# A change to a kernel

A Trainium2 kernel in Tile. Each change is traced through the code before it is run; then its result is given, and at the end why.

## The inputs

From the reference program:

~~~python
D_MODEL = 1024
BATCH = 1
SEQ = 256
DEPTH = 1
PLE_DIM = 256
EPS = 1e-6
SSD_HEADS = 16
SSD_HEAD_DIM = 64
SSD_INNER = SSD_HEADS * SSD_HEAD_DIM
SSD_GROUPS = 2
SSD_STATE = 64
SSD_CONV = 4
SSD_CHUNK = 128
SSD_CONV_CH = SSD_INNER + 2 * SSD_GROUPS * SSD_STATE
ATT_HEADS = 16
ATT_HEAD_DIM = 64
ATT_INNER = ATT_HEADS * ATT_HEAD_DIM
MOBA_BLOCK = 256
MOBA_TOPK = 3
MOBA_QCHUNK = 16
ROPE_THETA = 10000.0
IN_SPLITS = (SSD_INNER, SSD_CONV_CH, SSD_HEADS, ATT_INNER, ATT_INNER, ATT_INNER, D_MODEL, D_MODEL)
IN_WIDTH = 7440
N_GROUPS = 4
EXPERTS_PER_GROUP = 8
TOPK_IN_GROUP = 2
D_EXPERT = 256
kernel_name = "hybrid_ssd_moba_hiermoe_block"
~~~

The reference program's inputs, by name, type and shape:

~~~text
x: float32 [1, 256, 1024]
p: float32 [1, 1, 256, 256]
positions: int32 [1, 256]
attn_norm_w: float32 [1, 1024]
w_in: float32 [1, 1024, 7440]
conv_w: float32 [1, 4, 1280]
conv_b: float32 [1, 1280]
dt_bias: float32 [1, 16]
a_log: float32 [1, 16]
d_skip: float32 [1, 16]
ssd_norm_w: float32 [1, 1024]
w_ssd_out: float32 [1, 1024, 1024]
w_attn_out: float32 [1, 1024, 1024]
w_out: float32 [1, 1024, 1024]
moe_norm_w: float32 [1, 1024]
w_router_group: float32 [1, 1024, 4]
b_router_group: float32 [1, 4]
w_router_expert: float32 [1, 1024, 32]
b_router_expert: float32 [1, 32]
w_exp_gate: float32 [1, 4, 8, 1024, 256]
w_exp_up: float32 [1, 4, 8, 1024, 256]
w_exp_down: float32 [1, 4, 8, 256, 1024]
ple_norm_w: float32 [1, 1024]
w_ple: float32 [1, 256, 1024]
w_ple_gate: float32 [1, 1024, 1024]
final_norm_w: float32 [1024]
~~~

## The kernel

This version passes the check below. Parts that the changes do not touch are left out, as marked.

~~~python
from collections import deque
import numpy as np
import concourse.bass as bass
import concourse.tile as tile
from concourse import mybir
from concourse.bass import ds
F32 = mybir.dt.float32
F32R = mybir.dt.float32r
BF16 = mybir.dt.bfloat16
I32 = mybir.dt.int32
U32 = mybir.dt.uint32
AF = mybir.ActivationFunctionType
OP = mybir.AluOpType
AX = mybir.AxisListType
ET = mybir.EngineType
PSUM = bass.MemoryType.PSUM
DRAM = bass.MemoryType.DRAM
P = 128
D = 1024
S = 256
NT = S // P
NK = D // P
NE = 32
CAP = 32
NROUND = S // CAP
MAXOV = 16
EPS = 1e-6
NPAGE = 23
NQUART = 6
BIG = -1.0e30
MAGIC = 12582912.0
IN_CHUNKS = (
    [("bc", 2048, 256), ("x0", 1024, 512), ("x1", 1536, 512)]
    + [("t0", 2304, 464)]
    + [(f"t{i}", 2304 + 464 + 448 * (i - 1), 448) for i in range(1, 6)]
    + [("t6", 5008, 384)]
    + [("z0", 0, 512), ("z1", 512, 512)]
    + [("gs0", 5392, 512), ("gs1", 5904, 512), ("ga0", 6416, 512), ("ga1", 6928, 512)]
)
CST = {}
_o = 0
for _n, _w in (("ident", 128), ("tris", 128), ("ones", 128), ("slot1", 32), ("io32", 32), ("gid", 32), ("io16", 16),
               ("eid", 1), ("r32", 8)):
    CST[_n] = (_o, _w)
    _o += _w
CSTW = _o
CSA = {}
_o = 0
for _n, _w in (("triu", 128), ("zero", 128), ("cmask", 128), ("invf", 32)):
    CSA[_n] = (_o, _w)
    _o += _w
CSAW = _o
PAR = {}
_o = 0
for _n, _w in (("cw", 40), ("cb", 10), ("anw", 8), ("snw", 8), ("mnw", 8), ("pnw", 8), ("dskip", 8), ("alog", 16),
               ("dtb", 16), ("br", 36)):
    PAR[_n] = (_o, _w)
    _o += _w
PARW = _o
def two_over_pi_parts():
    from fractions import Fraction
    two_pi = Fraction("6.28318530717958647692528676655900576839433879875021164194988918461563281257241799725606965")
    r = 1 / two_pi
    parts = []
    e = -2
    for _ in range(6):
        q = Fraction(2) ** (e - 11)
        n = r // q
        parts.append(float(n * q))
        r -= n * q
        e -= 11
    return parts
def split_row_blocks(w, cols):
    out = []
    for c0, cw in cols:
        for h in range(2):
            out.append(w[h * 512:(h + 1) * 512, c0:c0 + cw].reshape(4, P, cw).transpose(1, 0, 2).reshape(-1))
    return np.concatenate(out)
def feature_cols(v):
    return v.reshape(-1, P).T
def lay_out(a):
# ... lines 82 to 85 left out
    def put(n, v):
        m, d = (CST, c) if n in CST else (CSA, ca)
        d[:, m[n][0]:m[n][0] + m[n][1]] = v
    put("ident", np.eye(P))
    put("triu", i[:, None] <= i[None, :])
    put("tris", i[:, None] < i[None, :])
# ... lines 92 to 98 left out
    put("eid", i[:, None])
    put("r32", CAP * np.arange(1, 9))
    f = lambda n: np.asarray(a[n])[0]
    par = np.concatenate([
        np.concatenate([feature_cols(f("conv_w")[t]) for t in range(4)], axis=1),
        feature_cols(f("conv_b")),
        feature_cols(f("attn_norm_w")),
        feature_cols(f("ssd_norm_w")),
        f("moe_norm_w").reshape(P, NK),
        feature_cols(f("ple_norm_w")),
        feature_cols(np.repeat(f("d_skip"), 64)),
        np.broadcast_to(f("a_log"), (P, 16)),
        np.broadcast_to(f("dt_bias"), (P, 16)),
        np.broadcast_to(np.concatenate([f("b_router_group"), f("b_router_expert")]), (P, 36)),
    ], axis=1)
    wr = np.concatenate([f("w_router_group"), f("w_router_expert")], axis=1)
    return {
        "cst": c,
        "csa": ca,
        "par": np.ascontiguousarray(par),
        "x": np.asarray(a["x"])[0],
        "p": np.asarray(a["p"])[0, 0],
        "pos": np.ascontiguousarray(np.asarray(a["positions"])[0].reshape(NT, P).T),
        "fnw": np.asarray(a["final_norm_w"])[None],
        "wr": wr.reshape(P, NK, 36),
        "w_in": split_row_blocks(f("w_in"), [(c0, cw) for _, c0, cw in IN_CHUNKS]),
        "w_so": split_row_blocks(f("w_ssd_out"), half),
        "w_ao": split_row_blocks(f("w_attn_out"), half),
        "w_o": split_row_blocks(f("w_out"), half),
        "w_pg": split_row_blocks(f("w_ple_gate"), half),
        "w_ple": f("w_ple"),
        "w_g": f("w_exp_gate").reshape(NE, D, 256),
        "w_u": f("w_exp_up").reshape(NE, D, 256),
        "w_d": f("w_exp_down").reshape(NE, 256, D),
    }
def build(tc, nc, A, out):
    from contextlib import ExitStack
    with ExitStack() as ctx:
        ctx.enter_context(tc.manual_schedule(engines={ET.SP}))
        emit(ctx, tc, nc, A, out)
def emit(ctx, tc, nc, A, out):
    V, SC, PE, G, SP = nc.vector, nc.scalar, nc.tensor, nc.gpsimd, nc.sync
    kp = ctx.enter_context(tc.tile_pool(name="keep", bufs=1))
    sm = ctx.enter_context(tc.tile_pool(name="small", bufs=2))
    pgp = ctx.enter_context(tc.tile_pool(name="pages", bufs=NPAGE))
    qp = ctx.enter_context(tc.tile_pool(name="quarter", bufs=NQUART))
    psp = ctx.enter_context(tc.tile_pool(name="psum", bufs=1, space=PSUM))
    drp = ctx.enter_context(tc.tile_pool(name="dram", bufs=1, space=DRAM))
    def pg(shape, name, dt=F32):
        return pgp.tile([P] + shape, dt, tag="pg", name=name)
    def qt(shape, name, dt=F32):
        return qp.tile([P] + shape, dt, tag="qt", name=name)
    def acc(shape, name):
        return psp.tile([P] + shape, F32, tag="acc", name=name, bufs=2)
    def ps1(shape, name, parts=P, dt=F32):
        return psp.tile([parts] + shape, dt, tag="s", name=name, bufs=2)
    def ps2(shape, name, parts=P, dt=F32):
        return psp.tile([parts] + shape, dt, tag="pt", name=name, bufs=1)
    def ps3(shape, name, parts=P):
        return psp.tile([parts] + shape, F32, tag="o", name=name, bufs=1)
    mm = lambda o, l, r, start, stop: PE.matmul(o, l, r, start=start, stop=stop, skip_group_check=True)
    cst = kp.tile([P, CSTW], F32, name="cst")
    par = kp.tile([P, PARW], F32, name="par")
    C = lambda n: cst[:, CST[n][0]:CST[n][0] + CST[n][1]]
    R = lambda n: par[:, PAR[n][0]:PAR[n][0] + PAR[n][1]]
    x_sb = pg([NT, D], "x_sb")
    early = pg([2048], "early")
    E_ = lambda n: early[:, CSA[n][0]:CSA[n][0] + CSA[n][1]]
    eo = [CSAW]
    def et(shape, parts=P):
        n = int(np.prod(shape))
        a = early[0:parts, eo[0]:eo[0] + n]
        eo[0] += n
        assert eo[0] <= 2048
        if len(shape) == 1:
            return a
        names = "abcd"[:len(shape)]
        return a.rearrange(f"p ({' '.join(names)}) -> p {' '.join(names)}", **dict(zip(names, shape)))
    SP.dma_start(x_sb[:, 0, :], A["x"][0:P, :])
    SP.dma_start(par, A["par"])
    SP.dma_start(x_sb[:, 1, :], A["x"][P:2 * P, :])
    SP.dma_start(cst, A["cst"])
    ident = C("ident")
    blocks = []
    off = 0
    for n, c0, cw in IN_CHUNKS:
        for h in range(2):
            blocks.append((n, h, "w_in", off, cw))
            off += P * 4 * cw
    for src in ("w_so", "w_ao"):
        for c in range(2):
            for h in range(2):
                blocks.append((f"{src}{c}", h, src, (c * 2 + h) * P * 2048, 512))
# ... lines 192 to 195 left out
    def w_load(b):
        n, h, src, off, cw = blocks[b]
        t = pg([4, cw], f"wr{b}")
        raws[b] = t
        ap = bass.AP(tensor=A[src].tensor, offset=A[src].offset + off, ap=[[4 * cw, P], [1, 4 * cw]])
        SP.dma_start(t.rearrange("p k c -> p (k c)"), ap)
    def split(hi, lo, src, pieces):
        n = src.shape[1]
        st = n // pieces
        for i in range(pieces):
            s = slice(i * st, (i + 1) * st)
            SC.copy(hi[:, s], src[:, s])
            V.tensor_tensor(lo[:, s], src[:, s], hi[:, s].bitcast(F32), op=OP.subtract)
    def w_split(b):
        cw = blocks[b][4]
        hi, lo = pg([4, cw], f"wh{b}", F32R), pg([4, cw], f"wl{b}", F32R)
        his[b], los[b] = hi, lo
        split(hi, lo, raws.pop(b), 4 if b < 2 else 2)
    w_load(0)
    w_load(1)
    pos_i = kp.tile([P, NT], I32, name="pos_i")
    SP.dma_start(pos_i, A["pos"])
    SP.dma_start(early[:, 0:CSAW], A["csa"])
    mhalf = kp.tile([P, 4], F32, name="mhalf")
    G.memset(mhalf, -0.5)
    def rms_inv(ss, n, scale, eps, name):
        v = sm.tile([P, n], F32, name="v" + name, tag="rv")
        r = sm.tile([P, n], F32, name="r" + name, tag="rr")
        V.tensor_scalar(v, ss, scale, eps, op0=OP.mult, op1=OP.add)
        G.tensor_tensor(r, v, mhalf[:, 0:n], op=OP.pow)
        return r
    hT_hi, hT_lo = pg([NK, S], "hT_hi", F32R), pg([NK, S], "hT_lo", F32R)
    xn = pg([NT, D], "xn")
    for t in range(NT):
        ss = sm.tile([P, 1], F32, name=f"ss{t}", tag="ss")
        if t == 0:
            SC.activation(xn[:, t, :], x_sb[:, t, :], AF.Square, accum_out=ss)
        else:
            V.scalar_tensor_tensor(xn[:, t, :], x_sb[:, t, :], 1.0, x_sb[:, t, :], op0=OP.mult, op1=OP.mult,
                                   accum_out=ss)
        inv = rms_inv(ss, 1, 1.0 / D, EPS, f"a{t}")
        V.tensor_scalar(xn[:, t, :], x_sb[:, t, :], inv, None, op0=OP.mult)
        for j in range(2):
            pt = ps1([4, P], f"hTp{t}{j}")
            for k4 in range(4):
                k = 4 * j + k4
                ts_ = slice(t * P, (t + 1) * P)
                PE.transpose(pt[:, k4, :], xn[:, t, k * P:(k + 1) * P], ident)
                SC.activation(hT_hi[:, k, ts_], pt[:, k4, :], AF.Copy, scale=R("anw")[:, k:k + 1])
                V.scalar_tensor_tensor(hT_lo[:, k, ts_], pt[:, k4, :], R("anw")[:, k:k + 1],
                                       hT_hi[:, k, ts_].bitcast(F32), op0=OP.mult, op1=OP.subtract)
    xn = None
    cwh = et([50])
    V.tensor_scalar(cwh, par[:, 0:50], 0.5, None, op0=OP.mult)
    CW = lambda tap, f: cwh[:, tap * 10 + f:tap * 10 + f + 1]
    CB = lambda f: cwh[:, 40 + f:41 + f]
    trig = {}
    def emit_trig():
        W2 = NT * 32
        posf = sm.tile([P, NT], F32, name="posf", tag="posf")
        V.tensor_copy(posf, pos_i)
        ang = sm.tile([P, W2], F32, name="ang", tag="ang")
        for t in range(NT):
            V.tensor_scalar(ang[:, t * 32:(t + 1) * 32], E_("invf"), posf[:, t:t + 1], None, op0=OP.mult)
        a1 = sm.tile([P, W2], F32R, name="ang1", tag="ang1")
        V.tensor_copy(a1, ang)
        a2 = sm.tile([P, W2], F32, name="ang2", tag="ang2")
        V.tensor_tensor(a2, ang, a1.bitcast(F32), op=OP.subtract)
        fr = et([W2])
        pr = sm.tile([P, W2], F32, name="pr", tag="pr")
        rd = sm.tile([P, W2], F32, name="rd", tag="rd")
        first = True
        parts = two_over_pi_parts()
        for part in parts:
            for src in (a1.bitcast(F32), a2):
                V.tensor_scalar(pr, src, part, None, op0=OP.mult)
                V.tensor_scalar(rd, pr, MAGIC, MAGIC, op0=OP.add, op1=OP.subtract)
                if first:
                    V.tensor_tensor(fr, pr, rd, op=OP.subtract)
                    first = False
                else:
                    V.tensor_tensor(pr, pr, rd, op=OP.subtract)
                    V.tensor_tensor(fr, fr, pr, op=OP.add)
        cs = et([NT, 64])
        sn = et([NT, 64])
        for dst, sh in ((cs, 0.25), (sn, 0.0)):
            q = sm.tile([P, W2], F32, name=f"q{sh}", tag="pr")
            r2 = sm.tile([P, W2], F32, name=f"rq{sh}", tag="rd")
            V.tensor_scalar(q, fr, sh, None, op0=OP.add)
            V.tensor_scalar(r2, q, MAGIC, MAGIC, op0=OP.add, op1=OP.subtract)
            V.tensor_tensor(q, q, r2, op=OP.subtract)
            V.tensor_scalar(q, q, 0.4999999, -0.4999999, op0=OP.min, op1=OP.max)
            SC.activation(dst[:, :, 32:64], q.rearrange("p (t f) -> p t f", t=NT), AF.Sin, scale=2.0 * np.pi)
        V.tensor_copy(cs[:, :, 0:32], cs[:, :, 32:64])
        V.tensor_scalar(sn[:, :, 0:32], sn[:, :, 32:64], -1.0, None, op0=OP.mult)
        trig["cs"], trig["sn"] = cs, sn
    emit_trig()
    T = {}
    def fm_chunk(b0, nf, rhs_hi, rhs_lo, name):
        ps = acc([nf, S], "ps_" + name)
        for h in range(2):
            ensure(b0 + h)
            hi, lo = his[b0 + h], los[b0 + h]
            for k4 in range(4):
                k = 4 * h + k4
                for f in range(nf):
                    fs = slice(f * P, (f + 1) * P)
                    st = k == 0 and f % 2 == 0
                    mm(ps[:, f, :], hi[:, k4, fs], rhs_hi[:, k, :], st, False)
                    mm(ps[:, f, :], hi[:, k4, fs], rhs_lo[:, k, :], False, False)
                    mm(ps[:, f, :], lo[:, k4, fs], rhs_hi[:, k, :], False, k == NK - 1)
                yield
            his.pop(b0 + h), los.pop(b0 + h)
        T[name] = ps
    def tm_chunk(b0, cw, name):
        ps = acc([NT, 512], "ps_" + name)
        for h in range(2):
            ensure(b0 + h)
            hi, lo = his[b0 + h], los[b0 + h]
            for k4 in range(4):
                k = 4 * h + k4
                for t in range(NT):
                    ts_ = slice(t * P, (t + 1) * P)
                    o = ps[:, t, 0:cw]
                    mm(o, hT_hi[:, k, ts_], hi[:, k4, :], k == 0, False)
                    mm(o, hT_hi[:, k, ts_], lo[:, k4, :], False, False)
                    mm(o, hT_lo[:, k, ts_], hi[:, k4, :], False, k == NK - 1)
                yield
            his.pop(b0 + h), los.pop(b0 + h)
        T[name] = ps
    loaded, splitted = [2], [0]
    def ensure(b):
        while splitted[0] <= min(b + 1, len(blocks) - 1):
            while loaded[0] <= min(splitted[0] + 1, len(blocks) - 1):
                w_load(loaded[0])
                loaded[0] += 1
            w_split(splitted[0])
            splitted[0] += 1
    def conv_silu(ps, raw, u, f0, nf, name):
        SC.copy(raw, ps)
        for f in range(nf):
            SC.activation(u[:, f, :], ps[:, f, :], AF.Identity, scale=CW(3, f0 + f), bias=CB(f0 + f))
        for f in range(nf):
            for d in (1, 2, 3):
                V.scalar_tensor_tensor(u[:, f, d:S], raw[:, f, 0:S - d], CW(3 - d, f0 + f), u[:, f, d:S],
                                       op0=OP.mult, op1=OP.add)
        SC.activation(raw, u, AF.Tanh)
        V.scalar_tensor_tensor(u, raw, 1.0, u, op0=OP.add, op1=OP.mult)
    def ev_bc():
        ssd_s = pg([4, 512], "ssd_s")
        T["ssd_s"] = ssd_s
        raw = ssd_s[:, 0].rearrange("p (f s) -> p f s", f=2)
        T["bc"] = ssd_s[:, 1].rearrange("p (f s) -> p f s", f=2)
        conv_silu(T.pop("ps_bc"), raw, T["bc"], 8, 2, "bc")
    def ev_x(c):
        if c == 0:
            T["xraw"] = pg([NK, S], "xraw")
            T["xs"] = pg([NK, S], "xsT")
        s = slice(4 * c, 4 * c + 4)
        conv_silu(T.pop(f"ps_x{c}"), T["xraw"][:, s], T["xs"][:, s], 4 * c, 4, f"x{c}")
        if c == 1:
            T.pop("xraw")
    def ev_t(i):
        ps = T.pop(f"ps_t{i}")
        cw = IN_CHUNKS[3 + i][2]
        a = 0
        if i == 0:
            V.tensor_tensor(T["dtv"], ps[:, :, 0:16], R("dtb")[:, None, :].to_broadcast([P, NT, 16]), op=OP.add)
            a = 16
        g = 448 * i
        while a < cw:
            w = g // D
            if w not in T:
                T[w] = pg([NT, D], f"qkv{w}")
            n = min(cw - a, D - g % D)
            SC.copy(T[w][:, :, g % D:g % D + n], ps[:, :, a:a + n])
            a += n
            g += n
    def ev_z(c):
        ps = T.pop(f"ps_z{c}")
        if c == 0:
            T["gz"] = pg([NK, S], "gz")
        g = T["gz"][:, 4 * c:4 * c + 4]
        SC.activation(g, ps, AF.Tanh, scale=0.5)
        V.scalar_tensor_tensor(g, g, 1.0, ps, op0=OP.add, op1=OP.mult)
    def ev_g(n, c):
        ps = T.pop(f"ps_{n}{c}")
        if c == 0:
            T["t" + n] = pg([NK, S], "t" + n)
        SC.activation(T["t" + n][:, 4 * c:4 * c + 4], ps, AF.Tanh, scale=0.5)
# ... lines 386 to 408 left out
    def ssd():
# ... lines 410 to 428 left out
        scr = drp.tile([16, NT, P], F32, name="scr")
        SC.dma_start(scr, acT)
        LT = []
# ... lines 432 to 445 left out
        pb = ps2([P], "btok")
        PE.transpose(pb, bc[:, 0, 0:P], ident)
        btok = et([P])
        SC.copy(btok, pb)
# ... lines 450 to 452 left out
        for c in range(NT):
            for j in range(2):
                px = ps1([4, P], f"xtok{c}{j}")
                for f in range(4):
                    PE.transpose(px[:, f, :], xs[:, 4 * j + f, c * P:(c + 1) * P], ident)
                V.tensor_tensor(Xdt[:, c, 512 * j:512 * j + 512].rearrange("p (h d) -> p h d", d=64),
                                px.rearrange("p f (a d) -> p (f a) d", d=64),
                                dt[:, c, 8 * j:8 * j + 8, None].to_broadcast([P, 8, 64]), op=OP.mult)
                yield
        XC = pg([NT, D], "XC")
# ... lines 463 to 506 left out
    def ssd_norm():
# ... lines 508 to 518 left out
        sc_ = sm.tile([P, 4], F32, name="ssqc", bufs=1)
# ... lines 520 to 524 left out
        for j in range(4):
            PE.transpose(pib[:, j, :], inv[:, j:j + 1].to_broadcast([P, P]), ident)
        hi, lo = pg([NK, S], "yn_hi", F32R), pg([NK, S], "yn_lo", F32R)
        for f in range(NK):
# ... lines 529 to 537 left out
    def rope(w):
        src = T.pop(w)
        dst = pg([NK, S], f"rT{w}")
        for t in range(NT):
            xv = src[:, t, :].rearrange("p (h d) -> p h d", d=64)
            tt = pg([2, 16, 64], f"ro{w}{t}")
            t1, t2 = tt[:, 0], tt[:, 1]
            cs = trig["cs"][:, t, None, :].to_broadcast([P, 16, 64])
            V.tensor_tensor(t1, xv, cs, op=OP.mult)
            for a in range(2):
                sn = trig["sn"][:, t, None, 32 * a:32 * a + 32].to_broadcast([P, 16, 32])
                V.tensor_tensor(t2[:, :, 32 * a:32 * a + 32], xv[:, :, 32 - 32 * a:64 - 32 * a], sn, op=OP.mult)
            V.tensor_tensor(t1, t1, t2, op=OP.add)
            yield
            t1f = t1.rearrange("p h d -> p (h d)")
            for j in range(2):
                pt = ps2([4, P], f"rt{w}{t}{j}")
                for f in range(4):
                    PE.transpose(pt[:, f, :], t1f[:, (4 * j + f) * P:(4 * j + f + 1) * P], ident)
                SC.copy(dst[:, 4 * j:4 * j + 4, t * P:(t + 1) * P], pt)
                yield
        T[f"r{w}"] = dst
    cm0 = E_("cmask")
    cm1 = early[:, CSA["zero"][0]:CSA["zero"][0] + 256]
    def attention():
        qT, kT, v = T.pop("r0"), T.pop("r1"), T.pop(2)
        OT_hi, OT_lo = pg([NK, S], "OT_hi", F32R), pg([NK, S], "OT_lo", F32R)
        H = 16
        pexp, ptT, po = {}, {}, {}
        def scores(h):
# ... lines 568 to 571 left out
            m = sm.tile([P, 2], F32, name=f"m{h}", tag="m", bufs=3)
# ... lines 573 to 575 left out
            nm = sm.tile([P, 2], F32, name=f"nm{h}", tag="nm", bufs=3)
            V.tensor_scalar(nm, m, -0.125, None, op0=OP.mult)
            e = qt([3 * P], f"e{h}")
            su = sm.tile([P, 2], F32, name=f"su{h}", tag="su", bufs=3)
# ... lines 580 to 585 left out
        def trans(h):
            e = pexp.pop(h)
            pt = ps2([3, P], f"eT{h}")
            for j in range(3):
                PE.transpose(pt[:, j, :], e[:, j * P:(j + 1) * P], ident)
            t = qt([3, P], f"eTs{h}")
            (SC.copy if h % 2 else V.tensor_copy)(t, pt)
            ptT[h] = t
        def pv(f):
            o = ps3([S], f"o{f}")
            for j in range(2):
                for hh in range(2):
                    h = 2 * f + hh
                    t = ptT[h].rearrange("p a b -> p (a b)")
                    r = (0, S) if j == 0 else (S, 3 * P)
                    mm(o[64 * hh:64 * hh + 64, j * P:S], v[:, j, 64 * h:64 * h + 64], t[:, r[0]:r[1]], j == 0, j == 1)
            for hh in range(2):
                ptT.pop(2 * f + hh)
            SC.copy(OT_hi[:, f, :], o)
            V.tensor_tensor(OT_lo[:, f, :], o, OT_hi[:, f, :].bitcast(F32), op=OP.subtract)
        for h in range(H + 3):
            if h < H:
                scores(h)
                yield
            if 0 <= h - 1 < H:
                trans(h - 1)
                yield
            if h >= 3 and h % 2:
                pv((h - 3) // 2)
                yield
        T["OT_hi"], T["OT_lo"] = OT_hi, OT_lo
    EW = {}
    nload = [0]
    def expert_load():
        i = nload[0]
        if i >= 3 * NE:
            return
        nload[0] += 1
        q, r = divmod(i, 12)
        e, w = 4 * q + r % 4, "gud"[r // 4]
        if w == "d":
            t = pg([2, D], f"wd{e}")
            SP.dma_start(t, A["w_d"][e].rearrange("(p c) d -> p c d", c=2))
        else:
            t = pg([NK, 256], f"w{w}{e}")
            SP.dma_start(t, A["w_" + w][e].rearrange("(p k) f -> p k f", k=NK))
        EW[w, e] = t
    sides = deque()
    def step(n=1):
        for _ in range(n):
            while sides:
                try:
                    next(sides[0])
                    break
                except StopIteration:
                    sides.popleft()
    step_no = [0]
    PRE = {}
    def run(gen, rate=1):
        for _ in gen:
            step(rate)
            step_no[0] += 1
            for _ in range(PRE.get(step_no[0], 0)):
                expert_load()
    b = 0
    T["dtv"] = kp.tile([P, NT, 16], F32, name="dtv")
    for n, c0, cw in IN_CHUNKS:
        if n[0] == "t":
            run(tm_chunk(b, cw, "ps_" + n))
        else:
            run(fm_chunk(b, cw // P, hT_hi, hT_lo, "ps_" + n))
        b += 2
        if n == "bc":
            ev_bc()
        elif n[0] == "x":
            ev_x(int(n[1]))
        elif n[0] == "t":
            ev_t(int(n[1:]))
            if n == "t0":
                sides.append(ssd())
            if n == "t2":
                sides.append(rope(0))
            if n == "t4":
                sides.append(rope(1))
            if n == "t6":
                sides.append(attention())
        elif n[0] == "z":
            ev_z(int(n[1]))
            if n == "z1":
                sides.appendleft(ssd_norm())
        else:
            ev_g(n[:2], int(n[2]))
    hT_hi = hT_lo = None
    for c in range(2):
        run(fm_chunk(b, 4, T["yn_hi"], T["yn_lo"], f"ps_so{c}"))
        b += 2
        s = slice(4 * c, 4 * c + 4)
        V.scalar_tensor_tensor(T["tgs"][:, s], T["tgs"][:, s], 1.0, T.pop(f"ps_so{c}"), op0=OP.add, op1=OP.mult)
    T.pop("yn_hi"), T.pop("yn_lo")
    while sides:
        step()
    mT_hi, mT_lo = pg([NK, S], "mT_hi", F32R), pg([NK, S], "mT_lo", F32R)
    for c in range(2):
        run(fm_chunk(b, 4, T["OT_hi"], T["OT_lo"], f"ps_ao{c}"))
        b += 2
        s = slice(4 * c, 4 * c + 4)
        ta, ts_ = T["tga"], T["tgs"]
        V.scalar_tensor_tensor(ta[:, s], ta[:, s], 1.0, T.pop(f"ps_ao{c}"), op0=OP.add, op1=OP.mult)
        V.tensor_tensor(ta[:, s], ta[:, s], ts_[:, s], op=OP.add)
        SC.copy(mT_hi[:, s], ta[:, s])
        V.tensor_tensor(mT_lo[:, s], ta[:, s], mT_hi[:, s].bitcast(F32), op=OP.subtract)
    for n in ("tga", "tgs", "OT_hi", "OT_lo"):
        T.pop(n)
    wrw = qt([NK, 64], "wrw")
    G.memset(wrw, 0.0)
    SP.dma_start(wrw[:, :, 0:36], A["wr"])
    V.tensor_tensor(wrw[:, :, 0:36], wrw[:, :, 0:36], R("mnw")[:, :, None].to_broadcast([P, NK, 36]), op=OP.mult)
    pso = [acc([D], f"pso{t}") for t in range(NT)]
    def out_proj():
        for h in range(2):
            for c in range(2):
                bb = b + 2 * h + c
                ensure(bb)
                hi, lo = his[bb], los[bb]
                for t in range(NT):
                    for k4 in range(4):
# ... lines 712 to 722 left out
    trisb = kp.tile([P, P], BF16, name="trisb")
    G.tensor_copy(trisb, C("tris"))
    onesb = kp.tile([P, P], BF16, name="onesb")
    G.memset(onesb, 1.0)
    lg = kp.tile([P, NT, 40], F32, name="lg")
    G.memset(lg[:, :, 4:8], BIG)
    mk = kp.tile([P, NT, NE], BF16, name="mk")
    comb = kp.tile([P, NT, NE], F32, name="comb")
    rk1 = kp.tile([P, NT, NE], F32, name="rk1")
    xmT = pg([NK, S], "xmT")
    h2_hi, h2_lo = pg([NT, D], "h2_hi", F32R), pg([NT, D], "h2_lo", F32R)
    def tn(shape, name, dt=F32):
        return sm.tile([P] + shape, dt, name=name, tag=name.rstrip("01"), bufs=2)
    later = []
    for t in range(NT):
# ... lines 738 to 744 left out
        for j in range(2):
            pt = ps1([4, P], f"xmT{t}{j}")
            for k4 in range(4):
                PE.transpose(pt[:, k4, :], x_sb[:, t, 4 * j + k4::NK], ident)
            (SC.copy if j else V.tensor_copy)(xmT[:, 4 * j:4 * j + 4, ts_], pt)
        for k in range(NK):
            mm(plg, xmT[:, k, ts_], wrw[:, k, :], k == 0, k == NK - 1)
# ... lines 752 to 792 left out
        later.append(combine)
    xmT = pso = None
    def gather(dst, rhs_of, n, name):
        for j in range(2):
            pgt = acc([4, n], f"gat{name}{j}")
            for k4 in range(4):
                k = 4 * j + k4
                for t in range(NT):
                    for i, src in enumerate((h2_hi, h2_lo)):
                        st = t == 0 and i == 0 and (k4 * n) % 512 == 0
                        mm(pgt[:, k4, :], src[:, t, k::NK], rhs_of(t), st, t == NT - 1 and i == 1)
            for k4 in range(4):
                k = 4 * j + k4
                if k % 2:
                    SC.activation(dst[:, k, :], pgt[:, k4, :], AF.Copy, scale=R("mnw")[:, k:k + 1])
                else:
                    V.tensor_scalar(dst[:, k, :], pgt[:, k4, :], R("mnw")[:, k:k + 1], None, op0=OP.mult)
    def hidden(pgu, n, name):
        hq = qt([512], "hq" + name)
        hd = hq[:, 0:256]
        SC.activation(hd[0:n], pgu[:, 0:256], AF.Tanh, scale=0.5)
        V.scalar_tensor_tensor(hd[0:n], hd[0:n], 1.0, pgu[:, 0:256], op0=OP.add, op1=OP.mult)
        V.scalar_tensor_tensor(hd[0:n], hd[0:n], 0.5, pgu[:, 256:512], op0=OP.mult, op1=OP.mult)
        pt = ps2([2, n], "hdT" + name)
        for c in range(2):
            PE.transpose(pt[:, c, :], hd[0:n, c::2], ident[0:n, 0:n])
        hT = hq[:, 256:512].rearrange("p (c n) -> p c n", c=2)
        SC.copy(hT[:, :, 0:n], pt)
        return hT
    def weights_T(sq, n, name):
        pw = ps2([NT, P], "swT" + name, parts=n)
        for t in range(NT):
            PE.transpose(pw[:, t, :], sq[:, t * n:(t + 1) * n], ident)
        sw = sq[:, 256:512].rearrange("p (t n) -> p t n", t=NT)
        SC.copy(sw[0:n], pw)
        return sw
    def scatter(sw, y, n, name):
        for t in range(NT):
            po = acc([D], f"sca{name}{t}")
            for c in range(2):
                s = slice(512 * c, 512 * c + 512)
                mm(po[:, s], sw[0:n, t, :], y[c][0:n], True, True)
                V.tensor_tensor(x_sb[:, t, s], x_sb[:, t, s], po[:, s], op=OP.add)
    hTg = {}
    def quad(q):
        if q % 2 == 0:
            g = pg([NK, 256], f"hTg{q}")
            sel = qt([NT, 8, CAP], f"sel{q}", F32R)
            for t in range(NT):
                V.tensor_tensor(sel[:, t], rk1[:, t, 4 * q:4 * q + 8, None].to_broadcast([P, 8, CAP]),
                                C("slot1")[:, None, :].to_broadcast([P, 8, CAP]), op=OP.is_equal)
            gather(g, lambda t: sel[:, t].rearrange("p e c -> p (e c)"), 256, str(q))
            hTg[q], hTg[q + 1] = (g, sel), (g, sel)
            while later:
                later.pop(0)()
        g, sel = hTg.pop(q)
        sel = sel[:, :, 4 * (q % 2):4 * (q % 2) + 4, :]
        o0 = P * (q % 2)
        es = range(4 * q, 4 * q + 4)
        pgu = ps1([512], f"gu{q}")
        for i, w in enumerate("gu"):
            for k in range(NK):
                for j, e in enumerate(es):
                    mm(pgu[32 * j:32 * j + 32, 256 * i:256 * i + 256], g[:, k, o0 + 32 * j:o0 + 32 * j + 32],
                       EW[w, e][:, k, :], k == 0, k == NK - 1)
            for e in es:
                EW.pop((w, e))
            prefetch(4)
        sq = qt([512], f"selw{q}")
        for t in range(NT):
            V.tensor_tensor(sq[:, t * P:(t + 1) * P].rearrange("p (e c) -> p e c", e=4), sel[:, t].bitcast(F32),
                            comb[:, t, 4 * q:4 * q + 4, None].to_broadcast([P, 4, CAP]), op=OP.mult)
        sw = weights_T(sq, P, str(q))
        hT = hidden(pgu, P, str(q))
        py = acc([D], f"py{q}")
        for c in range(2):
            for n in range(2):
                s = slice(512 * n, 512 * n + 512)
                for j, e in enumerate(es):
                    mm(py[32 * j:32 * j + 32, s], hT[:, c, 32 * j:32 * j + 32], EW["d", e][:, c, s], c == 0, c == 1)
        for e in es:
            EW.pop(("d", e))
        prefetch(4)
        y = [qt([512], f"ye{q}{c}") for c in range(2)]
        for c in range(2):
            SC.copy(y[c], py[:, 512 * c:512 * c + 512])
        scatter(sw, y, P, str(q))
    PG_ORDER = [(0, 0), (0, 1), (1, 0), (1, 1)]
    pgraw, tail = [], {}
    def tail_load(i):
        if i == 0:
            tail["pin"] = qt([NT, 256], "pin")
            SP.dma_start(tail["pin"], A["p"].rearrange("(t p) f -> p t f", p=P))
            tail["wple"] = pg([2, D], "wple")
            SP.dma_start(tail["wple"], A["w_ple"].rearrange("(k p) d -> p k d", p=P))
        elif i <= 4:
            kh, c = PG_ORDER[i - 1]
            raw = pg([4, 512], f"pgr{i}")
            SP.dma_start(raw.rearrange("p k c -> p (k c)"),
                         bass.AP(tensor=A["w_pg"].tensor, offset=A["w_pg"].offset + (2 * c + kh) * P * 2048,
                                 ap=[[2048, P], [1, 2048]]))
            pgraw.append(raw)
        elif i == 5:
            tail["fnw"] = pg([D], "fnwb")
            SP.dma_start(tail["fnw"], bass.AP(tensor=A["fnw"].tensor, offset=A["fnw"].offset, ap=[[0, P], [1, D]]))
    tails = [0]
    def prefetch(n):
        for _ in range(n):
            if nload[0] < 3 * NE:
                expert_load()
            elif tails[0] < 6:
                tail_load(tails[0])
                tails[0] += 1
    def overflow():
        pc = ps2([1], "ocnt", parts=NE)
        for t in range(NT):
            mm(pc, mk[:, t, :], onesb[:, 0:1], t == 0, t == NT - 1)
        ind = tn([8], "oind")[0:NE]
        cnt = tn([1], "ocn")[0:NE]
        V.tensor_copy(cnt, pc)
        V.tensor_scalar(ind, C("r32")[0:NE], cnt, None, op0=OP.is_lt)
        ext = tn([1], "oext")[0:NE]
        V.tensor_reduce(ext, ind, axis=AX.X, op=OP.add)
        pb = ps2([1], "obase", parts=NE)
        mm(pb, C("tris")[0:NE, 0:NE], ext, True, True)
        base = tn([1], "obs")[0:NE]
        V.tensor_copy(base, pb)
        posr = tn([8], "opos")[0:NE]
        V.tensor_scalar(posr, C("io16")[0:NE, 0:8], base, None, op0=OP.add)
        oh = tn([8, MAXOV], "ooh")[0:NE]
        V.tensor_tensor(oh, C("io16")[0:NE, None, :].to_broadcast([NE, 8, MAXOV]),
                        posr[:, :, None].to_broadcast([NE, 8, MAXOV]), op=OP.is_equal)
        V.tensor_tensor(oh, oh, ind[:, :, None].to_broadcast([NE, 8, MAXOV]), op=OP.mult)
        rhs = tn([2 * MAXOV + 1], "orhs")[0:NE]
        V.tensor_reduce(rhs[:, 0:MAXOV], oh.rearrange("p r i -> p i r"), axis=AX.X, op=OP.add)
        V.tensor_scalar(rhs[:, 0:MAXOV], rhs[:, 0:MAXOV], C("eid")[0:NE], None, op0=OP.mult)
        V.tensor_tensor(oh, oh, C("r32")[0:NE, :, None].to_broadcast([NE, 8, MAXOV]), op=OP.mult)
        V.tensor_reduce(rhs[:, MAXOV:2 * MAXOV], oh.rearrange("p r i -> p i r"), axis=AX.X, op=OP.add)
        V.tensor_copy(rhs[:, 2 * MAXOV:], ext)
        pl = ps2([2 * MAXOV + 1], "olist")
        mm(pl, C("ones")[0:NE, :], rhs, True, True)
        lst = kp.tile([P, 2 * MAXOV + 1], F32, name="olst")
        V.tensor_copy(lst, pl)
        lsi = kp.tile([1, 2 * MAXOV + 1], I32, name="olsi")
        V.tensor_copy(lsi, pl[0:1, :])
        nov = nc.values_load(lsi[0:1, 2 * MAXOV:2 * MAXOV + 1], min_val=0, max_val=MAXOV - 1,
                             skip_runtime_bounds_check_because="512 choices fill at most 15 rounds beyond the first")
        with tc.For_i(0, nov, 1) as it:
            e = nc.values_load(lsi[0:1, ds(it, 1)], engines=[ET.SP, ET.DVE], min_val=0, max_val=NE - 1,
                               skip_runtime_bounds_check_because="an index of an expert")
            wg, wu, wd = pg([NK, 256], "owg"), pg([NK, 256], "owu"), pg([2, D], "owd")
            SP.dma_start(wg, A["w_g"][ds(e, 1)].rearrange("a (p k) f -> p (a k) f", k=NK))
            SP.dma_start(wu, A["w_u"][ds(e, 1)].rearrange("a (p k) f -> p (a k) f", k=NK))
            SP.dma_start(wd, A["w_d"][ds(e, 1)].rearrange("a (p c) d -> p (a c) d", c=2))
            cur = sm.tile([P, NT, 2], F32, name="ocur", bufs=1)
            off = sm.tile([P, 1], F32, name="ooff", bufs=1)
            V.tensor_copy(off, lst[:, ds(it + MAXOV, 1)])
            V.tensor_copy(cur[:, :, 0:1], rk1[:, :, ds(e, 1)])
            V.tensor_copy(cur[:, :, 1:2], comb[:, :, ds(e, 1)])
            so = sm.tile([P, NT, CAP], F32R, name="oso", bufs=1)
            sow = qt([512], "osow")
            slots = sm.tile([P, CAP], F32, name="oslt", bufs=1)
            V.tensor_scalar(slots, C("slot1"), off, None, op0=OP.add)
            for t in range(NT):
                V.tensor_scalar(so[:, t], slots, cur[:, t, 0:1], None, op0=OP.is_equal)
                V.tensor_scalar(sow[:, t * CAP:(t + 1) * CAP], so[:, t].bitcast(F32), cur[:, t, 1:2], None, op0=OP.mult)
            g = qt([NK, CAP], "ohTg")
            gather(g, lambda t: so[:, t], CAP, "o")
            pgu = ps1([512], "guo", parts=CAP)
            for i, w in enumerate((wg, wu)):
                for k in range(NK):
                    mm(pgu[:, 256 * i:256 * i + 256], g[:, k, :], w[:, k, :], k == 0, k == NK - 1)
            sw = weights_T(sow, CAP, "o")
            hT = hidden(pgu, CAP, "o")
            y = [qt([512], f"yo{c}") for c in range(2)]
            for n in range(2):
                s = slice(512 * n, 512 * n + 512)
                py = ps1([512], f"pyo{n}", parts=CAP)
                for c in range(2):
                    mm(py, hT[:, c, 0:CAP], wd[:, c, s], c == 0, c == 1)
                SC.copy(y[n][0:CAP], py)
            scatter(sw, y, CAP, "o")
    prefetch(12)
    quad(0)
    quad(1)
    overflow()
    for q in range(2, 8):
        quad(q)
    prefetch(6)
    pin, wple, fnw = tail["pin"], tail.pop("wple"), tail["fnw"]
    ppt = ps2([2, S], "ppT")
    for k in range(2):
        for t in range(NT):
            PE.transpose(ppt[:, k, t * P:(t + 1) * P], pin[:, t, k * P:(k + 1) * P], ident)
    pT = qt([2, S], "pT")
    SC.copy(pT, ppt)
    pe_ = pg([NT, D], "pemb")
    for t in range(NT):
        for c in range(2):
            s = slice(512 * c, 512 * c + 512)
            pp = ps1([512], f"pp{t}{c}")
            for k in range(2):
                mm(pp, pT[:, k, t * P:(t + 1) * P], wple[:, k, s], k == 0, k == 1)
            SC.activation(pe_[:, t, s], pp, AF.Copy, scale=0.5)
    wple = None
    gw = []
    for i in range(4):
        hi, lo = pg([4, 512], f"pgh{i}", F32R), pg([4, 512], f"pgl{i}", F32R)
        split(hi, lo, pgraw[i], 4)
        pgraw[i] = None
        gw.append((hi, lo))
    x3_hi, x3_lo = pg([NK, S], "x3_hi", F32R), pg([NK, S], "x3_lo", F32R)
    inv3 = []
    junk = pg([NT, D], "junk3")
    for t in range(NT):
        ts_ = slice(t * P, (t + 1) * P)
        for j in range(2):
            pt = ps1([4, P], f"x3T{t}{j}")
            for k4 in range(4):
                k = 4 * j + k4
                PE.transpose(pt[:, k4, :], x_sb[:, t, k * P:(k + 1) * P], ident)
                SC.activation(x3_hi[:, k, ts_], pt[:, k4, :], AF.Copy, scale=R("pnw")[:, k:k + 1])
                V.scalar_tensor_tensor(x3_lo[:, k, ts_], pt[:, k4, :], R("pnw")[:, k:k + 1],
                                       x3_hi[:, k, ts_].bitcast(F32), op0=OP.mult, op1=OP.subtract)
        ss = tn([1], f"ss3{t}")
        SC.activation(junk[:, t, :], x_sb[:, t, :], AF.Square, accum_out=ss)
        inv = rms_inv(ss, 1, 1.0 / D, EPS, f"p{t}")
        hinv = tn([1], f"hinv{t}")
        V.tensor_scalar(hinv, inv, 0.5, None, op0=OP.mult)
        inv3.append(hinv)
    for t in range(NT):
        pgate = acc([D], f"pgate{t}")
        ts_ = slice(t * P, (t + 1) * P)
        for kh, c in PG_ORDER if t == 0 else sorted(PG_ORDER, key=lambda b: b[1]):
            hi, lo = gw[PG_ORDER.index((kh, c))]
            o = pgate[:, 512 * c:512 * c + 512]
            for k4 in range(4):
                k = 4 * kh + k4
                mm(o, x3_hi[:, k, ts_], hi[:, k4, :], k == 0, False)
                mm(o, x3_hi[:, k, ts_], lo[:, k4, :], False, False)
                mm(o, x3_lo[:, k, ts_], hi[:, k4, :], False, k == NK - 1)
        ss = tn([2], f"ssf{t}")
        fin = pg([2, D], f"fin{t}")
        for c in range(2):
            s = slice(512 * c, 512 * c + 512)
            th = fin[:, 0, s]
            SC.activation(th, pgate[:, s], AF.Tanh, scale=inv3[t])
            V.scalar_tensor_tensor(th, th, 1.0, pe_[:, t, s], op0=OP.add, op1=OP.mult)
            V.tensor_tensor(x_sb[:, t, s], x_sb[:, t, s], th, op=OP.add)
            SC.activation(th, x_sb[:, t, s], AF.Square, accum_out=ss[:, c:c + 1])
        st = tn([1], f"sst{t}")
        V.tensor_tensor(st, ss[:, 0:1], ss[:, 1:2], op=OP.add)
        inv = rms_inv(st, 1, 1.0 / D, EPS, f"f{t}")
        for c in range(2):
            s = slice(512 * c, 512 * c + 512)
            V.scalar_tensor_tensor(fin[:, 1, s], x_sb[:, t, s], inv, fnw[:, s], op0=OP.mult, op1=OP.mult)
            SP.dma_start(out[t * P:(t + 1) * P, s], fin[:, 1, s])
def kernel(**inputs):
    import concourse.bacc as bacc
    from concourse.bass_utils import run_bass_kernel_spmd
    nc = bacc.Bacc("TRN2", target_bir_lowering=False, num_devices=1)
    arrays = lay_out(inputs)
    aps = {n: nc.dram_tensor("in_" + n, v.shape, mybir.dt.from_np(v.dtype), kind="ExternalInput").ap()
           for n, v in arrays.items()}
    out = nc.dram_tensor("out", (S, D), F32, kind="ExternalOutput").ap()
    with tile.TileContext(nc) as tc:
        build(tc, nc, aps, out)
    r = run_bass_kernel_spmd(nc, [{"in_" + n: np.ascontiguousarray(v) for n, v in arrays.items()}], core_ids=[0])
    return r.results[0]["out"].reshape(1, S, D)
~~~

## The check

Each version is built for the chip and then run in the instruction-level simulator with its race detector on. The run must end, and the outputs must be finite and agree with the reference within bounds. A version can fail by a data race, a semaphore race, a deadlock, NaN or inf, wrong values, a read of memory that it has not written, or a refusal by the build. The simulator fills memory that was never written with NaN and refuses most reads of bytes that still belong to an earlier tile. Tile gives a tile its slot at its first write; tiles of one tag take their slots in the order in which the code first writes them, while other ready work may be reordered; a deadlock over slots is found when the kernel is built. The race detector takes semaphore waits and drains, with what follows from them, as order. Queue order serves between TensorE's matmuls and transposes, except in the row-tile case below; on another engine it does not order a compute instruction's write after an earlier compute instruction's read, whatever the distance. It also counts as data races, when nothing orders them, two engines on one PSUM bank and 32-partition quadrant, reads included; two matmuls from different row tiles of one tiling mode into one bank and quadrant; and two Pool instructions in which different Q7 cores both read or both write the same 16 partitions, the cores being counted from each operand's start partition. A wait on an engine's compute instruction covers its earlier compute instructions. Most reads of SBUF or PSUM bytes last written under another tensor's name are refused, padding included.

## Change 1, to the kernel above

~~~diff
--- before.py
+++ after.py
@@ -22,10 +22,12 @@
 NK = D // P
 NE = 32
 CAP = 32
+PREFETCH = {}
+NRING = 18
 NROUND = S // CAP
 MAXOV = 16
 EPS = 1e-6
-NPAGE = 23
+NPAGE = 22
 NQUART = 6
 BIG = -1.0e30
 MAGIC = 12582912.0
@@ -142,6 +144,7 @@
     sm = ctx.enter_context(tc.tile_pool(name="small", bufs=2))
     pgp = ctx.enter_context(tc.tile_pool(name="pages", bufs=NPAGE))
     qp = ctx.enter_context(tc.tile_pool(name="quarter", bufs=NQUART))
+    gp = ctx.enter_context(tc.tile_pool(name="gathered", bufs=1))
     psp = ctx.enter_context(tc.tile_pool(name="psum", bufs=1, space=PSUM))
     drp = ctx.enter_context(tc.tile_pool(name="dram", bufs=1, space=DRAM))
     def pg(shape, name, dt=F32):
@@ -239,8 +242,10 @@
             pt = ps1([4, P], f"hTp{t}{j}")
             for k4 in range(4):
                 k = 4 * j + k4
+                PE.transpose(pt[:, k4, :], xn[:, t, k * P:(k + 1) * P], ident)
+            for k4 in range(4):
+                k = 4 * j + k4
                 ts_ = slice(t * P, (t + 1) * P)
-                PE.transpose(pt[:, k4, :], xn[:, t, k * P:(k + 1) * P], ident)
                 SC.activation(hT_hi[:, k, ts_], pt[:, k4, :], AF.Copy, scale=R("anw")[:, k:k + 1])
                 V.scalar_tensor_tensor(hT_lo[:, k, ts_], pt[:, k4, :], R("anw")[:, k:k + 1],
                                        hT_hi[:, k, ts_].bitcast(F32), op0=OP.mult, op1=OP.subtract)
@@ -289,7 +294,6 @@
         V.tensor_copy(cs[:, :, 0:32], cs[:, :, 32:64])
         V.tensor_scalar(sn[:, :, 0:32], sn[:, :, 32:64], -1.0, None, op0=OP.mult)
         trig["cs"], trig["sn"] = cs, sn
-    emit_trig()
     T = {}
     def fm_chunk(b0, nf, rhs_hi, rhs_lo, name):
         ps = acc([nf, S], "ps_" + name)
@@ -640,7 +644,7 @@
                 except StopIteration:
                     sides.popleft()
     step_no = [0]
-    PRE = {}
+    PRE = PREFETCH
     def run(gen, rate=1):
         for _ in gen:
             step(rate)
@@ -662,6 +666,7 @@
         elif n[0] == "t":
             ev_t(int(n[1:]))
             if n == "t0":
+                emit_trig()
                 sides.append(ssd())
             if n == "t2":
                 sides.append(rope(0))
@@ -836,7 +841,7 @@
     hTg = {}
     def quad(q):
         if q % 2 == 0:
-            g = pg([NK, 256], f"hTg{q}")
+            g = gp.tile([P, NK, 256], F32, tag="hTg", name=f"hTg{q}")
             sel = qt([NT, 8, CAP], f"sel{q}", F32R)
             for t in range(NT):
                 V.tensor_tensor(sel[:, t], rk1[:, t, 4 * q:4 * q + 8, None].to_broadcast([P, 8, CAP]),
@@ -940,10 +945,8 @@
         with tc.For_i(0, nov, 1) as it:
             e = nc.values_load(lsi[0:1, ds(it, 1)], engines=[ET.SP, ET.DVE], min_val=0, max_val=NE - 1,
                                skip_runtime_bounds_check_because="an index of an expert")
-            wg, wu, wd = pg([NK, 256], "owg"), pg([NK, 256], "owu"), pg([2, D], "owd")
-            SP.dma_start(wg, A["w_g"][ds(e, 1)].rearrange("a (p k) f -> p (a k) f", k=NK))
-            SP.dma_start(wu, A["w_u"][ds(e, 1)].rearrange("a (p k) f -> p (a k) f", k=NK))
-            SP.dma_start(wd, A["w_d"][ds(e, 1)].rearrange("a (p c) d -> p (a c) d", c=2))
+            ow = pg([2048], "ow")
+            wgu, wd = ow.rearrange("p (k f) -> p k f", k=NK), ow.rearrange("p (c d) -> p c d", c=2)
             cur = sm.tile([P, NT, 2], F32, name="ocur", bufs=1)
             off = sm.tile([P, 1], F32, name="ooff", bufs=1)
             V.tensor_copy(off, lst[:, ds(it + MAXOV, 1)])
@@ -959,9 +962,11 @@
             g = qt([NK, CAP], "ohTg")
             gather(g, lambda t: so[:, t], CAP, "o")
             pgu = ps1([512], "guo", parts=CAP)
-            for i, w in enumerate((wg, wu)):
+            for i, w in enumerate(("w_g", "w_u")):
+                SP.dma_start(wgu, A[w][ds(e, 1)].rearrange("a (p k) f -> p (a k) f", k=NK))
                 for k in range(NK):
-                    mm(pgu[:, 256 * i:256 * i + 256], g[:, k, :], w[:, k, :], k == 0, k == NK - 1)
+                    mm(pgu[:, 256 * i:256 * i + 256], g[:, k, :], wgu[:, k, :], k == 0, k == NK - 1)
+            SP.dma_start(wd, A["w_d"][ds(e, 1)].rearrange("a (p c) d -> p (a c) d", c=2))
             sw = weights_T(sow, CAP, "o")
             hT = hidden(pgu, CAP, "o")
             y = [qt([512], f"yo{c}") for c in range(2)]
@@ -972,7 +977,7 @@
                     mm(py, hT[:, c, 0:CAP], wd[:, c, s], c == 0, c == 1)
                 SC.copy(y[n][0:CAP], py)
             scatter(sw, y, CAP, "o")
-    prefetch(12)
+    prefetch(NRING - nload[0])
     quad(0)
     quad(1)
     overflow()
@@ -1011,6 +1016,8 @@
             for k4 in range(4):
                 k = 4 * j + k4
                 PE.transpose(pt[:, k4, :], x_sb[:, t, k * P:(k + 1) * P], ident)
+            for k4 in range(4):
+                k = 4 * j + k4
                 SC.activation(x3_hi[:, k, ts_], pt[:, k4, :], AF.Copy, scale=R("pnw")[:, k:k + 1])
                 V.scalar_tensor_tensor(x3_lo[:, k, ts_], pt[:, k4, :], R("pnw")[:, k:k + 1],
                                        x3_hi[:, k, ts_].bitcast(F32), op0=OP.mult, op1=OP.subtract)
~~~

### Trace

1. The hunks in order.
 a. Constants: `PREFETCH = {}`, `NRING = 18`, `NPAGE` 23 to 22 (tag `pg`).
 b. New SBUF pool `gp` with `bufs=1`.
 c. `hTp`: four transposes first, then the four ACT/DVE evacuations (PSUM tag `s`).
 d. `emit_trig()` leaves its early place.
 e. `PRE = PREFETCH`.
 f. `emit_trig()` now runs after `ev_t(0)`, before `sides.append(ssd())`.
 g. `hTg` moves from tag `pg` to `gp`.
 h. Overflow loop: `owg`, `owu`, `owd` become one page `ow` with views `wgu` and `wd`; the loads move between the matmul groups.
 i. `prefetch(12)` becomes `prefetch(NRING - nload[0])`.
 j. `x3T`: the same reordering as c.

2. Space. A page is at most 2048 fp32, so 8192 bytes per partition. Before: 23 × 8192 = 188416. After: 22 × 8192 = 180224, plus `hTg` [8, 256] fp32 = 8192, giving 188416. The total is unchanged, so no lack of space arises.

3. Hunks c and j. `pt` is [4, 128] fp32 = 2048 bytes, one bank. Four transposes fill columns 0, 128, 256, 384; then ACT and DVE read each block. Does a later transpose damage an earlier block? A transpose start clears bits, not data, and nothing accumulates, which the Trainium skill's PSUM page says is fine for four transposes in one bank. ACT and DVE reading one bank are ordered by the same-bank tracking. In `hTp`, `ts_` is now set in the second loop before its use; the transposes do not use it. In `x3T`, `ts_` is set above and `k` is recomputed. Values are identical.

4. Hunks d and f. Writers and readers of the trig bytes: `et` is a bump allocator in `early`. `cwh` takes 50 words, then `fr` 64, `cs` 128, `sn` 128, and `ssd`'s pieces follow. Between the old and new place the printed code (`conv_silu`, `ev_bc`, `ev_x`, `ev_t`) makes no `et` call, so offsets and their sum are as before. First reader: `trig["cs"]` in `rope`, appended only after `t2`; `emit_trig` runs after `t0`. Inputs `pos_i` and `E_("invf")` were loaded by DMA near the start, and `early` is still needed by `cm0`. The `sm` tags `pr` and `rd` have two buffers, and their sequence is unchanged. No unwritten read appears.

5. Hunks e and i. `PRE.get(step, 0)` on an empty dict loads nothing, so `nload[0]` is 0 and 18 loads are issued: `g0..3`, `u0..3`, `d0..3`, `g4..7`, `u4`, `u5`. Quad q needs loads through 12q+11 and 18+12q have been issued by its start. For q = 7 that would be 102, capped at 96. Every `EW` key exists before use.

6. How is a page released, by last access or by the Python name? In `overflow`, `pc`, `pb` and `pl` are all `ps2`, a tag with `bufs=1`, and all three names remain alive while the next is first written. That code passes, so a held name does not hold the slot; the release follows the last accessor. `early` therefore does not occupy a page in the expert phase merely because closures keep it, unless the omitted router lines use it.

7. Pages in the expert phase. Long-lived: `x_sb`, `h2_hi`, `h2_lo` = 3. Ring: 18. Sum 21 of 22. In quad 0, the four gates are released by their matmuls, then `prefetch(4)` takes four: back to 18. The same holds for the four ups and four downs. After quad 1 the ring still has 18, and `ow` takes page 22. Is there a cycle at the loop? The ring's last loads before it wait on quad 1's down matmuls, which precede the loop and need only loaded pages. SP is kept in code order, and no load needed earlier stands behind them. The total fits exactly; with the old three pages it would have been 24. `combine` is left out; whether it asks for pages is not visible.

8. The tail loads shift. By the end of quad 5, 18 + 72 = 90 loads are issued. Quad 6: the first `prefetch(4)` gives 94; the second gives 2 experts, then `tail_load(0)` (`pin`, `wple`) and `tail_load(1)`; the third gives `tail_load(2..5)`. Pages at the second call: 4 released, 2 + 1 + 1 taken. At the third: 4 released, 4 taken. The ring count stays 18.

9. `pin` now enters tag `qt` in quad 6. Live there: `sel6`, `pin`, `selw6`, `hq6`, `ye60`, `ye61` = 6 of `NQUART` 6. Before `pin`, `sel6` may coexist with `sel4` and quad 5's four, also 6; `pin` waits for one of those, all ended by earlier work. In quad 7 the four temporaries are replaced as quad 6's scatter finishes. The SP queue stopped at `pin` blocks no expert load. All six fit and no cycle forms.

10. Final phase pages: `x_sb`, `fnw`, `pe_`, eight split pages, `x3_hi`, `x3_lo`, `junk`, two `fin`: 16. At the start there are four raw pages plus `wple`, `fnw`, `x_sb`, `pe_`. Both are below 22.

11. Hunk g. `hTg0` is written in quad 0 and last read by quad 1's gate and up matmuls. `hTg2` is first written in quad 2 by ACT and DVE and waits for that release. Those matmuls depend on weights loaded already. One buffer costs overlap only.

12. Hunk h. Loop trip, in order: the gather fills `g`; SP writes `wgu` from `w_g` (128 × 8 × 256 words, the whole page); eight matmuls read it into columns 0-255; SP writes `w_u` into the same bytes; eight matmuls fill columns 256-511; SP writes `wd` (2 × 1024 words, again the whole page); the `py` matmuls read it. Does a DMA overwrite weights still being read? Both views come from the tile `ow`, so the write after read is tracked and the DMA waits for the PE completion. The read after write is tracked too. The name is the same `ow`, so no foreign bytes are read. The index `e` was already loaded for SP and DVE, and the DMAs remain on SP.

13. Accumulation in `guo`: the up group's start clears the bank's bits, not data. The gate group is closed by then, since the `w_u` load waits for its last read. `hidden` reads both halves afterwards. The values hold. On the next trip the loop barrier separates the reuse, and trip zero needs no previous contents.

14. The first phase has one page fewer: 22 instead of 23. Printed live pages around `t0`: `x_sb`, `early`, two `hT`, at most 6 weight pages in `ensure`, `ssd_s`, `xs`, `qkv0` = 13. `ssd` then adds `Xdt`, `XC` and others in lines left out, besides `qkv1`, `qkv2` and `gz`. Around `ga`: 4 + 6 + `tgs`, `tga`, two `yn`, `rT0`, `rT1`, `v`, two `OT` = 19. The printed points fit; the peak inside `ssd` and `ssd_norm` cannot be formed because those lines are left out.

15. Weighing. No race, unwritten read, illegal operand or changed value follows from the printed lines. What remains is slot exhaustion (D), either in the unseen part of `ssd` or if `combine` took pages; nothing printed shows it. The riskiest new access is the `w_u` DMA over `ow`, closed by both views being of one tracked tile. The forecast is a pass.

Verdict before the run: it passes the check (chance of passing: 77 in 100).

### Result

The version passed the check.

## Why change 1 passed

A near version deadlocked:

~~~text
DeadlockException: Deadlock detected!
Tile owg_3605 (needed by I-3589, BassTileLoopBlock from kernel.py::945) is waiting for a slot of tag 'pg' of pool 'pages' (bufs=22); only 21 of that tag's slots are held (by h2_hi_3059, h2_lo_3060, wd10_3490, wd11_3492, wd8_3454, wd9_3456, wg10_3395, wg11_3397, wg12_3494, wg13_3496, wg14_3530, wg15_3532, wg8_3359, wg9_3361, wu10_3450, wu11_3452, wu12_3534, wu13_3536, wu8_3399, wu9_3401, x_sb_79), but this control-flow block can't start until as many are free as its body uses.
If the tiles on a line above must be live at the same time, raise bufs= for their tag or give some of them another tag.
  line 1065, in kernel: with tile.TileContext(nc) as tc:
~~~

From that version to this one:

~~~diff
--- before.py
+++ after.py
@@ -946,8 +946,6 @@
             e = nc.values_load(lsi[0:1, ds(it, 1)], engines=[ET.SP, ET.DVE], min_val=0, max_val=NE - 1,
                                skip_runtime_bounds_check_because="an index of an expert")
-            wg, wu, wd = pg([NK, 256], "owg"), pg([NK, 256], "owu"), pg([2, D], "owd")
-            SP.dma_start(wg, A["w_g"][ds(e, 1)].rearrange("a (p k) f -> p (a k) f", k=NK))
-            SP.dma_start(wu, A["w_u"][ds(e, 1)].rearrange("a (p k) f -> p (a k) f", k=NK))
-            SP.dma_start(wd, A["w_d"][ds(e, 1)].rearrange("a (p c) d -> p (a c) d", c=2))
+            ow = pg([2048], "ow")
+            wgu, wd = ow.rearrange("p (k f) -> p k f", k=NK), ow.rearrange("p (c d) -> p c d", c=2)
             cur = sm.tile([P, NT, 2], F32, name="ocur", bufs=1)
             off = sm.tile([P, 1], F32, name="ooff", bufs=1)
@@ -965,7 +963,9 @@
             gather(g, lambda t: so[:, t], CAP, "o")
             pgu = ps1([512], "guo", parts=CAP)
-            for i, w in enumerate((wg, wu)):
+            for i, w in enumerate(("w_g", "w_u")):
+                SP.dma_start(wgu, A[w][ds(e, 1)].rearrange("a (p k) f -> p (a k) f", k=NK))
                 for k in range(NK):
-                    mm(pgu[:, 256 * i:256 * i + 256], g[:, k, :], w[:, k, :], k == 0, k == NK - 1)
+                    mm(pgu[:, 256 * i:256 * i + 256], g[:, k, :], wgu[:, k, :], k == 0, k == NK - 1)
+            SP.dma_start(wd, A["w_d"][ds(e, 1)].rearrange("a (p c) d -> p (a c) d", c=2))
             sw = weights_T(sow, CAP, "o")
             hT = hidden(pgu, CAP, "o")
~~~

The tightest place is the page pool at the overflow loop. With `prefetch(NRING - nload[0])` and `NRING = 18`, each quad refills what it frees, so after `quad(1)` 18 weight pages stay held: experts 8 to 11 complete (12), four gates and two ups of 12 to 15 (6). `x_sb`, `h2_hi` and `h2_lo` make 21 of `NPAGE = 22`. One page is free.

The near version's message lists exactly those 21 and names `owg_3605`. Its body used three pages, `owg`, `owu`, `owd`; 21 + 3 = 24. The rule comes from the message: the control-flow block cannot start until as many slots are free as its body uses. The held weights are read only by quads after the loop. That cycle is found at build, so no program reaches a chip.

`ow = pg([2048], "ow")` needs one page: 21 + 1 = 22. Reuse stays sound because `wgu` and `wd` view one tile, so Tile orders each `SP.dma_start` after the matmuls that read the previous contents.

The same three pages stand in the earlier passing kernel. There `prefetch(12)` with `NPAGE = 23` protected them: 12 + 3 + 3 = 18.

The trace in hindsight. Step 7 decided it: 21 of 22 held, `ow` takes the last, 24 with three pages. The message confirms the 21 tile by tile. Step 12 closed the other risk, reuse of one page by three loads. 

Step 7 reached the count without stating that the loop block needs all its pages free before it starts. Step 6 inferred release by last access from passing code; the message supports it, since `early` is not among the holders. Steps 7 and 14 left open `combine`, `ssd` and `ssd_norm`, whose lines are left out; the pass settles that their pages fit here, and the message shows no page of `combine` held at the loop.

To carry over. When a change deepens a weight ring held across a Tile loop block, add the ring and the long-lived tiles of that tag to every further page the loop body uses, and compare the sum with `bufs`. When a page is shared by successive loads, check that all views come from one tile.
